# A change to a kernel

A Trainium2 kernel in raw Bass. Each change is traced through the code before it is run; then its result is given, and at the end why.

## The inputs

From the reference program:

~~~python
D_MODEL = 1024
BATCH = 1
SEQ = 512
DEPTH = 2
N_MIXERS = 4
F32 = jnp.float32
ROPE_THETA = 10000.0
DEEPNORM_ALPHA = (2.0 * DEPTH) ** 0.25
DEEPNORM_BETA = (8.0 * DEPTH) ** -0.25
LN_EPS = 1e-5
NEG_INF = -1e30
D_FF = ((8 * D_MODEL + 3 * 256 - 1) // (3 * 256)) * 256
RWKV_HEAD_DIM = 64
RWKV_HEADS = D_MODEL // RWKV_HEAD_DIM
RWKV_LORA_DECAY = 64
RWKV_LORA_ICLR = 64
RWKV_LORA_GATE = 128
RWKV_GN_EPS = 64e-5
GDN_HEAD_DIM = 128
GDN_HEADS = D_MODEL // GDN_HEAD_DIM
GDN_CONV = 4
GDN_CHUNK = 64
GDN_QKV = 3 * GDN_HEADS * GDN_HEAD_DIM
GDN_PROJ = 4 * GDN_HEADS * GDN_HEAD_DIM + 2 * GDN_HEADS
DIFF_HEADS = 8
DIFF_HEAD_DIM = D_MODEL // (2 * DIFF_HEADS)
ATTN_Q_BLOCK = 128
SWA_HEAD_DIM = 64
SWA_Q_HEADS = D_MODEL // SWA_HEAD_DIM
SWA_KV_HEADS = SWA_Q_HEADS // 8
SWA_WINDOW = 128
SWA_QKV = (SWA_Q_HEADS + 2 * SWA_KV_HEADS) * SWA_HEAD_DIM
D_MIX = D_MODEL
MLA_HEADS = 4
MLA_NOPE = 128
MLA_ROPE = 64
MLA_V = 128
Q_LORA = 384
KV_LORA = 256
ROPE_BASE = 10000.0
def setup_inputs(seed=0):
    out = dict(first_inputs(seed))
    for name, value in second_inputs(seed + 1).items():
        if name != "x":
            out[name + "_2"] = value
    return out
def setup_inputs(seed=0):
    import zlib
    import numpy as np
    out = dict(_drawn_inputs(seed))
    spreads = {}
    factors = {'rwkv_w1': 8.0,
     'rwkv_w2': 8.0,
     'rwkv_a0': 6.042,
     'rwkv_k_k': 3.654,
     'rwkv_gn_g': 8.0,
     'rwkv_gn_b': 8.0,
     'gdn_norm_g': 8.0,
     'g_qn_2': 8.0,
     'g_kvn_2': 8.0,
     's_pool_2': 8.0,
     'b_mconv_2': 8.0,
     'b_i_2': 41.834,
     'g_mh_2': 8.0,
     'b_fconv_2': 8.0}
    for name, (base, spread) in spreads.items():
        noise = np.random.default_rng([zlib.crc32(name.encode()), seed]).standard_normal(out[name].shape)
        drawn = base * np.exp(spread * noise) if base else spread * noise
        out[name] = jnp.asarray(drawn.astype(out[name].dtype))
    for name, factor in factors.items():
        out[name] = (out[name] * factor).astype(out[name].dtype)
    return out
~~~

## The kernel

This version passes the check below. Parts that the changes do not touch are left out, as marked.

~~~python
from contextlib import ExitStack
import concourse.bass as bass
import numpy as np
from concourse import mybir
F32 = mybir.dt.float32
F32R = mybir.dt.float32r
U32 = mybir.dt.uint32
ALU = mybir.AluOpType
ACT = mybir.ActivationFunctionType
AX_X = mybir.AxisListType.X
ds = bass.ds
P = 128
T = 512
D = 1024
KD = D // P
FF = 2816
KF = FF // P
C = 128
NC = T // C
# ... lines 20 to 42 left out
    spread8 = np.zeros((P, 8 * P))
# ... lines 44 to 61 left out
    at, where = 0, {}
# ... lines 63 to 67 left out
class Core:
# ... lines 69 to 73 left out
        self.const_sb = self.sb("const", [P, CONST_KEPT])
# ... lines 75 to 78 left out
        self.ps = ctx.enter_context(nc.psum_tensor("ps", [P, 8, 512], F32))
        self.col_at = {}
        self.n_cols = 0
        self.used = []
# ... lines 83 to 97 left out
        at = int(n * KD * T)
        if (at, dims) not in self.views:
# ... lines 100 to 102 left out
    def rounded_tiles(self, n, tiles=KD):
        return [self.rounded(n + k // KD, min(KD, tiles - k // KD * KD), T)[:, k % KD] for k in range(tiles)]
    def const(self, name, rows=P):
        at, n = CONST_AT[name]
        return self.const_sb[0:rows, at:at + n]
    def col(self, name, k=0, n=1):
        at = self.col_at[name] + k
        return self.cols[:, at:at + n]
    def semaphores(self, *names):
        self.count += 1
        for s in self.older:
            self.nc.release_semaphore(s)
        self.older, self.used = self.used, [self.nc.alloc_semaphore(f"{n}_{self.count}") for n in names]
        return self.used
    def clear_before(self, sp):
        for s in self.older:
            sp.sem_clear(s)
# ... lines 120 to 123 left out
            def _(sp):
                self.clear_before(sp)
CONST_KEPT = CONST_AT["cos"][0]
def turn_rows(core, loads, groups, extra_loads=(), clear=True):
    nc = core.nc
    rows = core.slot(8, len(groups), P)
    loaded, turned, copied = core.semaphores("rows_loaded", "rows_turned", "columns_copied")
    plan = []
    for g, group in enumerate(groups):
        at = 0
        first = core.n_cols
# ... lines 135 to 143 left out
        def _(sp):
            core.clear_before(sp)
            for dst, src in loads:
                sp.dma_start(dst, src).then_inc(loaded, 16)
            for g, at, n, view in plan:
                sp.dma_start(rows[at:at + n, g, :], view).then_inc(loaded, 16)
        @block.tensor
        def _(pe):
            pe.wait_ge(loaded, 16 * (len(plan) + len(loads)))
            for g, (first, n) in enumerate(groups):
                if g >= 2:
                    pe.wait_ge(copied, g - 1)
                nc.tensor.transpose(core.ps[:, g % 2, 0:n], rows[0:n, g, :],
                                    core.const("ident", n)[:, 0:n]).then_inc(turned, 1)
        @block.vector
        def _(dve):
            for g, (first, n) in enumerate(groups):
                dve.wait_ge(turned, g + 1)
                nc.vector.tensor_copy(core.cols[:, first:first + n], core.ps[:, g % 2, 0:n]).then_inc(copied, 1)
def load_x(core, x_dram):
    nc = core.nc
    rows = core.slot(0, 4, D)
    loaded, turned, copied = core.semaphores("x_loaded", "x_turned", "x_copied")
    with nc.Block() as block:
        @block.sync
        def _(sp):
            core.clear_before(sp)
            sp.dma_start(rows, x_dram.rearrange("o (a p) d -> p (o a) d", p=P)).then_inc(loaded, 16)
# ... lines 172 to 182 left out
        def _(dve):
            for k in range(KD):
                dve.wait_ge(turned, k + 1)
                nc.vector.tensor_copy(core.x[:, k], core.ps[:, k % 2]).then_inc(copied, 1)
# ... lines 187 to 198 left out
    last = nc.vector.tensor_scalar(acc, rows[:, 0], core.cond[:, 0:1], None, ALU.mult)
    for k in range(1, KD):
        dve.drain()
        last = nc.vector.scalar_tensor_tensor(acc, rows[:, k], core.cond[:, k:k + 1], acc, ALU.mult, ALU.add)
    return last
def modulation(core, layer, ada_w, blocks):
    nc = core.nc
    W = 512
    U = 2
    ring = core.slot(0, U, KD, W)
    acc = core.slot(4, U, W)
    loaded = core.semaphores("loaded_0", "loaded_1", "weighed", "summed", "cond_ready", "sums_done")
    weighed, summed, cond_ready, sums_done = loaded[2:]
# ... lines 212 to 214 left out
        def _(sp):
            core.clear_before(sp)
            for s in range(U):
                sp.dma_start(ring[:, s], view[:, :, s * W:(s + 1) * W]).then_inc(loaded[s], 16)
            with sp.Fori(1, blocks // U) as i:
                for s in range(U):
                    sp.wait_ge(weighed, (i - 1) * U + s + 1)
                    sp.dma_start(ring[:, s], view[:, :, ds(i * (U * W) + s * W, W)]).then_inc(loaded[s], 16)
        @block.scalar
        def _(act):
            nc.scalar.activation(core.cond[:], core.col("c", 0, KD), ACT.Silu).then_inc(cond_ready, 1)
# ... lines 226 to 249 left out
        self.layer, self.first, self.width, self.rounds = layer, first, width, rounds
        self.view = ada_w[layer].rearrange("(k p) n -> p k n", p=P)
        self.ring, self.acc = core.slot(ring_at, 2, KD, width), core.slot(acc_at, 2, width)
def layer_norm(core, gain, bias, summed=True):
    nc = core.nc
    z = core.x
    mean, rstd = core.stats[:, 0], core.stats[:, 1]
    square = core.slot(9, 2, T)
    (mean_summed, centred, squared, square_used, var_summed, root_ready, normed) = core.semaphores(
        "mean_summed", "centred", "squared", "square_used", "var_summed", "root_ready", "normed")
    with nc.Block() as block:
        @block.sync
        def _(sp):
            core.clear_before(sp)
# ... lines 264 to 277 left out
        def _(act):
            squares(core, act, square, centred, square_used, squared)
            act.wait_ge(var_summed, 1)
            nc.scalar.activation(rstd, rstd, ACT.Sqrt).then_inc(root_ready, 1)
            for k in range(KD):
                act.wait_ge(normed, k + 1)
                nc.scalar.activation(core.x[:, k], z[:, k], ACT.Identity, bias=core.col(bias, k), scale=core.col(gain, k))
# ... lines 285 to 298 left out
def squares(core, act, square, centred, square_used, squared, between=None):
# ... lines 300 to 306 left out
def modulate(core, layer, half, u, shifted=None):
# ... lines 308 to 312 left out
        def _(sp):
            core.clear_before(sp)
# ... lines 315 to 324 left out
def linear(core, weight, tiles, kt, rhs, ring, vector=None, scalar=None, U=2, parts=1, width=P):
# ... lines 326 to 328 left out
    loaded, done, freed = sems[:U], sems[U], sems[U + 1]
    assert tiles % U == 0
    n = tiles // U
    def drain(eng, each):
        with eng.Fori(0, n) as i:
            for s in range(U):
                eng.wait_ge(done, i * U + (U + s + 1))
                each(eng, i * U + s, [core.ps[:, s * parts + q] for q in range(parts)], s).then_inc(freed, 1)
    with nc.Block() as block:
        @block.sync
        def _(sp):
            core.clear_before(sp)
            with sp.Fori(0, n) as i:
                for s in range(U):
                    sp.wait_ge(done, i * U + (s + 1))
                    for q in range(parts):
                        sp.dma_start(ring[:, s * parts + q], weight(i * U + s, q)).then_inc(loaded[s], 16)
# ... lines 346 to 360 left out
            def _(dve):
                drain(dve, vector)
        if scalar is not None:
            @block.scalar
            def _(act):
                drain(act, scalar)
def columns(w, j, n=P):
    return w[:, ds(j * P, n)].rearrange("(k p) m -> p k m", p=P)
def products(core, tiles, kt, weight, rhs, ring_at, vector=None, scalar=None, make=None, parts=1, accumulate=False,
             U=4, extra=(), feed=None, split=True, twice=(), norm=None, square_at=None, sums=None, ride=None):
# ... lines 371 to 383 left out
    loaded = sems[:U]
# ... lines 385 to 389 left out
        mean, rstd = core.stats[:, 0], core.stats[:, 1]
# ... lines 391 to 427 left out
    with nc.Block() as block:
# ... lines 429 to 507 left out
        def _(act):
            if norm is not None:
# ... lines 510 to 516 left out
                for k in range(KD + 1):
                    if k < KD:
                        act.wait_ge(normed, k + 1)
                        nc.scalar.activation(core.x[:, k], core.x[:, k], ACT.Identity, bias=core.col(bias, k),
                                             scale=core.col(gain, k)).then_inc(scaled, 1)
# ... lines 522 to 584 left out
def residual(core, layer, half, w, rhs, ring_at, kt=KD, parts=1):
# ... lines 586 to 607 left out
def feed_forward(core, layer, norm, w_in, w_out, gate_first=True, conv=None, ride=None):
    nc = core.nc
    gq = 0 if gate_first else 1
    gate = core.stats
    h = core.slot(4.5, KF, T)
    def activate(act, j, banks, s, more):
# ... lines 614 to 616 left out
        else:
            act.wait_ge(convolved, j + 1)
            nc.scalar.activation(gate[:, s], gate[:, s], ACT.Silu,
                                 bias=core.cols[:, ds(j + conv[1], 1)]).then_inc(gated, 1)
# ... lines 621 to 634 left out
    residual(core, layer, 1, w_out, (h, core.rounded_tiles(0, KF), core.rounded_tiles(4.5, KF)), 7.25, kt=KF // 2, parts=2)
HR = 16
DECAY = float(np.exp(-0.5))
def rwkv_projections(core, A):
    nc = core.nc
    u, xx = core.slot(0, KD, T), core.slot(1, KD, T)
    mix = core.slot(2, 2, KD, T)
    rkv = core.slot(5, 3 * KD, T)
# ... lines 643 to 649 stand in the diff
        return nc.vector.scalar_tensor_tensor(mix[:, i % 2 if i > 2 else 0, k], xx[:, k], core.col("mu", i * KD + k), u[:, k],
                                              ALU.mult, ALU.add)
    loaded, mixed, summed = core.semaphores("lora_loaded", "mixed", "inner_summed")
    rank = {3: 64, 4: 64, 5: 128}
    with nc.Block() as block:
        @block.sync
        def _(sp):
            core.clear_before(sp)
            for i, name in ((3, "rwkv_w1"), (4, "rwkv_a1"), (5, "rwkv_g1")):
                sp.dma_start(down[i], A[name].rearrange("o (k p) m -> p (o k) m", p=P)).then_inc(loaded, 16)
            for i, name in ((3, "rwkv_w2"), (4, "rwkv_a2")):
                sp.dma_start(up[i], A[name].rearrange("o r n -> (o r) n")).then_inc(loaded, 16)
        @block.vector
        def _(dve):
            for i in (3, 4, 5):
                if i == 5:
                    dve.wait_ge(summed, 1)
                for k in range(KD):
                    lerp(dve, i, k).then_inc(mixed, 1)
        @block.tensor
        def _(pe):
            pe.wait_ge(loaded, 80)
            for i in (3, 4, 5):
                for k in range(KD):
                    pe.wait_ge(mixed, (i - 3) * KD + k + 1)
                    last = nc.tensor.matmul(core.ps[0:rank[i], i], down[i][:, k], mix[:, i % 2, k],
                                            start=k == 0, stop=k == KD - 1)
                last.then_inc(summed, 1)
        @block.scalar
        def _(act):
            for i, f in ((3, ACT.Tanh), (4, ACT.Identity), (5, ACT.Sigmoid)):
                act.wait_ge(summed, i - 2)
                nc.scalar.activation(inner[0:rank[i], i - 3], core.ps[0:rank[i], i], f)
    for m, name in enumerate("rkv"):
        products(core, KD, KD,
                 lambda j, q: A["rwkv_w_rkv"][0, m, :, ds(j * P, P)].rearrange("(k p) m -> p k m", p=P),
                 (mix[:, 0], core.rounded_tiles(3), core.rounded_tiles(2)), 8,
# ... lines 687 to 726 stand in the diff
    with nc.Block() as block:
        @block.sync
        def _(sp):
# ... lines 730 to 735 stand in the diff
            act.wait_ge(floored, 1)
            nc.scalar.activation(rows, rows, ACT.Sqrt).then_inc(rooted, 1)
            act.wait_ge(running, 1)
            act.wait_ge(bonus_summed, 1)
            nc.scalar.activation(t3, lw, ACT.Exp).then_inc(risen, 1)
            nc.scalar.activation(t4, lw, ACT.Exp, scale=-1.0).then_inc(fallen, 1)
            nc.scalar.activation(first[:], mid[:], ACT.Exp, scale=-1.0)
# ... lines 743 to 753 stand in the diff
                    pe.wait_ge(kk_done, i - 3)
                nc.tensor.matmul(core.ps[:, i % 4], core.const("spread16", HR)[:, i * P:(i + 1) * P], rows, start=True,
                                 stop=True).then_inc(spread, 1)
            for i in range(KD):
                pe.wait_ge(product, i + 1)
                last = nc.tensor.matmul(core.ps[0:HR, 4], core.const("heads16")[:, i * HR:(i + 1) * HR], t3[:, i],
                                        start=i == 0, stop=i == KD - 1)
            last.then_inc(bonus_summed, 1)
        @block.vector
# ... lines 763 to 768 stand in the diff
            dve.wait_ge(head_summed, 1)
            nc.vector.tensor_scalar(rows, core.ps[0:HR, 5], 1e-6, None, ALU.add).then_inc(floored, 1)
            dve.drain()
            nc.vector.tensor_tensor(k, k, t4, ALU.mult)
            dve.wait_ge(rooted, 1)
            nc.vector.reciprocal(rows, rows).then_inc(inverted, 1)
# ... lines 775 to 807 left out
def rwkv_chunks(core):
    nc = core.nc
    R, Aa, B, K, V = (core.slot(n, KD, T) for n in (5, 2, 1, 6, 7))
    HT = KD // 2
# ... lines 812 to 817 left out
    turned = core.slot(8, 2, 3, HT * C)
# ... lines 819 to 821 left out
    S = core.stats[:].rearrange("p a t -> p (a t)")[:, 0:KD * 64].rearrange("p (k v) -> p k v", k=KD)
# ... lines 823 to 829 left out
    ident = core.const("ident")
# ... lines 831 to 843 left out
        def _(sp):
            core.clear_before(sp)
# ... lines 846 to 1043 left out
        nc.vector.tensor_tensor(four(XT, g), core.const("ident").unsqueeze(1).to_broadcast([P, 4, C]), four(XT, g),
                                ALU.subtract).then_inc(seed_sb, 1)
# ... lines 1046 to 1065 left out
def rwkv_output(core, A):
# ... lines 1067 to 1069 left out
    sq = core.slot(4, 2, T)
    rows = core.slot(4, 4, T)[0:HR, 2]
# ... lines 1072 to 1078 left out
        def _(sp):
            core.clear_before(sp)
            sp.dma_start(g2, A["rwkv_g2"].rearrange("o r n -> (o r) n")).then_inc(loaded, 16)
# ... lines 1082 to 1107 left out
        def _(act):
            for k in range(KD):
                act.wait_ge(centred, k + 1)
                if k >= 2:
                    act.wait_ge(var_summed, k - 1)
                nc.scalar.activation(sq[:, k % 2], y[:, k], ACT.Square).then_inc(squared, 1)
            act.wait_ge(floored, 1)
            nc.scalar.activation(rows, rows, ACT.Sqrt).then_inc(rooted, 1)
# ... lines 1116 to 1143 left out
HG = 8
# ... lines 1145 to 1149 left out
        last = nc.vector.scalar_tensor_tensor(tmp[:, back:T], ps[:, 0:T - back], tap(taps - 1 - back), tmp[:, back:T],
                                              ALU.mult, ALU.add)
    return last
def gdn_projections(core, A):
# ... lines 1154 to 1165 left out
    def activate(act, j, banks, s, more):
        convolved, freed = more
        act.wait_ge(convolved, j + 1)
        return nc.scalar.activation(flat(qkv[:, ds(j, 1)]), tmp[:, s % 2], ACT.Silu)
    products(core, 3 * KD, KD, lambda j, q: columns(w, j), (u, high, low), 8, vector=convolve, scalar=activate,
# ... lines 1171 to 1184 stand in the diff
            core.clear_before(sp)
            sp.dma_start(wg, w[:, 4 * D:4 * D + 2 * HG].rearrange("(k p) m -> p k m", p=P)).then_inc(loaded, 16)
            sp.dma_start(alog, A["gdn_a_log"].rearrange("o h -> h o")).then_inc(loaded, 16)
# ... lines 1188 to 1219 stand in the diff
            dve.wait_ge(loaded, 48)
# ... lines 1221 to 1226 stand in the diff
            dve.drain()
            nc.vector.tensor_scalar(g, g, alog, -1.0, ALU.mult, ALU.mult)
            dve.drain()
            nc.vector.tensor_tensor_scan(gc, core.const("carry", HG), g, 0.0, ALU.mult, ALU.add).then_inc(cum, 1)
# ... lines 1231 to 1296 stand in the diff
    def tile8(slot, quarter):
        return core.area[:, slot, quarter * 1024:(quarter + 1) * 1024].rearrange("p (h t) -> p h t", h=HG)
    kq = core.slot(5, HG, 2, C)
    k_c, k_left = tile8(5, 2), tile8(5, 3)
    k_old, v_beta = core.slot(6, 2, HG, C), core.slot(6.5, 2, HG, C)
    left_t, upto = core.slot(7, 2, HG, C), core.slot(7.5, 2, HG, C)
    XT, X, W = core.slot(8, 2, HG, C), tile8(8, 2), tile8(8, 3)
    strict, Z = tile8(9, 0), tile8(9, 1)
    S = core.stats[:].rearrange("p a t -> p (a t)").rearrange("p (h t) -> p h t", h=HG)
    total = core.total[:, 0:2 * HG].rearrange("p (s h) -> p s h", s=2)
    beta, gc, rise, fall = (core.gate_rows[:, i] for i in range(4))
    ident = core.const("ident")
    G = 2
    (staged, spread, differ, decayed, ready, gram_ps, gram_sb, left_ps, left_sb, seed_sb, x_ps, x_sb, w_ps, w_sb, xw_ps,
     x_new, xt_ps, xt_sb, xt_last_ps, xt_last, z_ps, z_sb, u_ps, u_sb, s_ps, s_new, o_ps, o_sb) = core.semaphores(
        "staged", "spread", "differ", "decayed", "ready", "gram_ps", "gram_sb", "left_ps", "left_sb", "seed_sb", "x_ps",
        "x_sb", "w_ps", "w_sb", "xw_ps", "x_new", "xt_ps", "xt_sb", "xt_last_ps", "xt_last", "z_ps", "z_sb", "u_ps",
        "u_sb", "s_ps", "s_new", "o_ps", "o_sb")
    inverse = (seed_sb, x_ps, x_sb, w_ps, w_sb, xw_ps, x_new, xt_ps, xt_sb, xt_last_ps, xt_last)
    def steps(eng, front, tail):
        front(0, 0, None)
        with eng.Fori(0, NC // 2 - 1) as i:
            front(i * 2 + 1, 1, (i * 2, 0))
            front(i * 2 + 2, 0, (i * 2 + 1, 1))
        front(NC - 1, 1, (NC - 2, 0))
        tail(NC - 1, 1)
    def pair(b):
        return core.ps[:, b:b + 2].rearrange("p b (h t) -> p (b h) t", h=4)
    def chunk(t, c):
        return t[:, :, ds(c * C, C)]
    with nc.Block() as block:
        @block.sync
        def _(sp):
            core.clear_before(sp)
# ... lines 1331 to 1340 left out
        def _(pe):
# ... lines 1342 to 1364 left out
                    last = nc.tensor.matmul(out(h), left_t[:, s, h], Z[:, h], start=True, stop=True)
                last.then_inc(s_ps, 1)
            def front(n, s, before):
                if before is not None:
                    pe.wait_ge(xt_last, n * G)
                for i, rows in enumerate((gc, beta, rise, fall)):
                    if i == 3:
                        pe.wait_ge(differ, n + 1)
                    for h in range(HG):
                        last = nc.tensor.matmul(core.ps[:, 2 * (i % 3) + h // 4, (h % 4) * C:(h % 4 + 1) * C],
                                                core.const("spread8", HG)[:, h * P:(h + 1) * P], rows[:, ds(n * C, C)],
                                                start=True, stop=True)
                    last.then_inc(spread, 1)
                if before is not None:
                    z_products(*before)
                pe.wait_ge(ready, n + 1)
                pe.wait_ge(staged, n + 1)
                for h in range(HG):
                    bank = core.ps[:, h // 2, (h % 2) * 2 * C:(h % 2 + 1) * 2 * C]
# ... lines 1384 to 1436 left out
        def _(dve):
            nc.vector.memset(S, 0.0).then_inc(s_new, 1)
            dve.drain()
            def new_state(n, s):
                dve.wait_ge(s_ps, n + 1)
                nc.vector.tensor_tensor(S, S, total[:, s].unsqueeze(2).to_broadcast([P, HG, C]), ALU.mult)
                dve.drain()
                nc.vector.tensor_tensor(S, S, pair(6), ALU.add).then_inc(s_new, 1)
            def front(n, s, before):
                dve.wait_ge(spread, n * 4 + 1)
                for h in range(HG):
                    last = nc.vector.tensor_scalar(upto[:, s, h], pair(0)[:, h], core.gate_cols[:, ds(n * HG + h, 1)], 0.0,
                                                   ALU.subtract, ALU.min)
                last.then_inc(differ, 1)
                dve.wait_ge(spread, n * 4 + 2)
                nc.vector.tensor_tensor(kq[:, :, 0], chunk(k, n), pair(2), ALU.mult)
                nc.vector.tensor_tensor(v_beta[:, s], chunk(v, n), pair(2), ALU.mult)
                dve.drain()
                dve.wait_ge(spread, n * 4 + 3)
                nc.vector.scalar_tensor_tensor(k_old[:, s], kq[:, :, 0], -1.0, pair(4), ALU.mult, ALU.mult)
                nc.vector.tensor_copy(total[:, s], pair(4)[:, :, C - 1])
                dve.wait_ge(staged, n + 1)
                nc.vector.tensor_tensor(chunk(q, n), chunk(q, n), pair(4), ALU.mult)
# ... lines 1460 to 1469 stand in the diff
                    here = slice(2 * b, 2 * b + 2)
                    nc.vector.tensor_tensor(strict[:, here], grams[:, :, 0], strict[:, here], ALU.mult)
                    nc.vector.tensor_tensor(upto[:, s, here], grams[:, :, 1], upto[:, s, here], ALU.mult).then_inc(gram_sb, 1)
                dve.drain()
                invert_start(core, dve, n, G, lambda g: four(strict, g), XT[:, s], *inverse)
                for lev in range(len(LEVELS)):
                    if before is not None and lev == 4:
                        new_state(*before)
# ... lines 1478 to 1500 stand in the diff
REST = LAT + ROPE
# ... lines 1502 to 1505 left out
def layer_projections(core, A, layer):
# ... lines 1507 to 1509 left out
    U = NPROJ // 2
    def feed(sp, ring, loaded, done):
        for j in range(NPROJ):
            if j >= U:
                sp.wait_ge(done, j + 1)
            to, into = ring[:, j % U], loaded[j % U]
# ... lines 1516 to 1525 left out
    at, n = CONST_AT[name]
    return core.slot(3, KD * T)[:, 3 * T + at - CONST_KEPT:3 * T + at - CONST_KEPT + n]
def heads_and_pool(core, A, layer):
# ... lines 1529 to 1536 left out
    sq = core.slot(9, 2, T)
    rstd = core.slot(9, KD, T)[:, 2:4]
    scale = float((NOPE + ROPE) ** -0.5)
# ... lines 1540 to 1542 left out
    wg = core.slot(4, KD * T)[:, 2304:2304 + KD * 2 * HM].rearrange("p (k m) -> p k m", k=KD)
    weights = core.slot(4, KD * T)[:, 2432:2432 + 6 * 64].rearrange("p (w k m) -> p w k m", w=3, k=2)
    bias = core.total[0:HM, 0:2]
    conv, mq, mk = core.slot(8, 2, T), core.slot(8, KD, T)[:, 2:4], core.slot(8, KD, T)[:, 4:6]
    mv = core.slot(8, KD * T)[:, 6 * T:6 * T + 4 * 256].rearrange("p (a n) -> p a n", a=4)
    li, xf, soft, B, F, M, floor = (core.m_rows[:, i] for i in range(7))
# ... lines 1549 to 1761 left out
def attentions(core):
# ... lines 1763 to 1774 left out
    sq, rstd = core.slot(4, KD, T)[:, 4:6], core.slot(4, KD, T)[:, 6:8]
# ... lines 1776 to 1782 left out
    with nc.Block() as block:
        @block.sync
        def _(sp):
            core.clear_before(sp)
# ... lines 1787 to 1825 left out
                nc.tensor.matmul(core.ps[0:HM, 7, a * P:T], core.const("pick8")[:, HG - 1 - h:HG - 1 - h + HM], g,
                                 start=n == 0, stop=n == len(items) - 1, skip_group_check=True).then_inc(m_used, 1)
            for h in range(HM):
                nc.tensor.matmul(core.ps[:, 2 + h], core.const("spread8", HM)[:, h * P:(h + 1) * P], M,
                                 start=True, stop=True).then_inc(m_peak_ps, 1)
# ... lines 1831 to 1881 left out
                nc.vector.tensor_tensor(w[:, a * P:(a + 1) * P], w[:, a * P:(a + 1) * P], core.const("upto"), ALU.mult)
# ... lines 1883 to 1925 left out
        def _(act):
            def rise(n):
                end = (items[n][1] + 1) * P
                top, total = (small[:, 3 * (n % 2) + i:3 * (n % 2) + i + 1] for i in range(2))
# ... lines 1930 to 1932 left out
            def m_rise(n):
                a = items[n][1]
                act.wait_ge(m_differ, n + 1)
                nc.scalar.activation(weight[:, n % 2, a * P:T], weight[:, n % 2, a * P:T], ACT.Exp,
                                     scale=-1.0).then_inc(m_risen, 1)
# ... lines 1938 to 1961 left out
def store_output(core, out):
    nc = core.nc
    rows = core.slot(0, 4, D)
    turned, copied, stored = core.semaphores("turned", "copied", "stored")
    with nc.Block() as block:
        @block.sync
        def _(sp):
            core.clear_before(sp)
            for a in range(4):
                sp.wait_ge(copied, 2 * (a + 1))
                sp.dma_start(out[0, a * P:(a + 1) * P, :], rows[:, a]).then_inc(stored, 16)
            sp.wait_ge(stored, 64)
# ... lines 1974 to 1985 left out
        def _(dve):
            for n in range(8):
                dve.wait_ge(turned, n + 1)
                nc.vector.tensor_copy(rows[:, n // 2, (n % 2) * 512:(n % 2 + 1) * 512], core.ps[:, n % 4]).then_inc(copied, 1)
def network(nc, A, const, out, stop=None):
    with ExitStack() as ctx:
        core = Core(nc, ctx, const)
        core.lora_inner = core.sb("lora_inner", [P, 3, T])
# ... lines 1994 to 2000 stand in the diff
            return ap.rearrange(pattern, **sizes)
        def vec(name, layer=0):
# ... lines 2003 to 2029 left out
        core.m_rows = core.slot(6, KD, T)[0:HM]
# ... lines 2031 to 2057 left out
        def _(sp):
            core.clear_before(sp)
        @block.vector
        def _(dve):
            nc.vector.tensor_scalar(core.one_less_k_a[:], core.col("k_a", 0, KD), -1.0, 1.0, ALU.mult, ALU.add)
_OUTS = [((1, T, D), "float32")]
def kernel(**inputs):
# ... lines 2065 to 2067 left out
    arrays, A = {}, {}
# ... lines 2069 to 2073 left out
        A[name] = nc.dram_tensor(f"in_{name}_dram", a.shape, mybir.dt.from_np(a.dtype), kind="ExternalInput").ap()
    arrays["const_dram"] = CONST
    const = nc.dram_tensor("const_dram", CONST.shape, F32, kind="ExternalInput").ap()
# ... lines 2077 to 2081 left out
~~~

## The check

Each version is built for the chip and then run in the instruction-level simulator with its race detector on. The run must end, and the outputs must be finite and agree with the reference within bounds. A version can fail by a data race, a semaphore race, a deadlock, NaN or inf, wrong values, a read of memory that it has not written, or a refusal by the build. The simulator fills memory that was never written with NaN and refuses most reads of bytes that still belong to an earlier tile.

## Change 1, to the kernel above

~~~diff
--- before.py
+++ after.py
@@ -643,7 +643,7 @@
     lora = core.slot(4, 4096)
     down = {3: lora[:, 0:512].rearrange("p (k m) -> p k m", k=KD), 4: lora[:, 512:1024].rearrange("p (k m) -> p k m", k=KD),
             5: lora[:, 1024:2048].rearrange("p (k m) -> p k m", k=KD)}
-    up = {3: lora[0:64, 2048:3072], 4: lora[0:64, 3072:4096]}
+    up = core.lora_up = {3: lora[0:64, 2048:3072], 4: lora[0:64, 3072:4096]}
     inner = core.lora_inner
     modulate(core, 0, 0, u, xx)
     def lerp(dve, i, k):
@@ -687,40 +687,15 @@
                  scalar=lambda act, j, banks, s, more: nc.scalar.copy(flat(rkv[:, ds(j + m * KD, 1)]), banks[0]),
                  make=lambda dve, k: lerp(dve, m, k),
                  ride=Ride(core, 0, A["ada_w"], (m + 1) * 2 * KD, 256, 2, 7, 4) if m < 2 else None)
-    lw, a = core.slot(0, KD, T), core.slot(1, KD, T)
-    summed, taken = core.semaphores("outer_summed", "banks_taken")
-    with nc.Block() as block:
-        @block.sync
-        def _(sp):
-            core.clear_before(sp)
-        @block.tensor
-        def _(pe):
-            for n in range(2 * KD):
-                which, k = 3 + n // KD, n % KD
-                if n >= 4:
-                    pe.wait_ge(taken, n - 3)
-                nc.tensor.matmul(core.ps[:, n % 4], up[which][:, k * P:(k + 1) * P], inner[0:64, which - 3],
-                                 start=True, stop=True).then_inc(summed, 1)
-        @block.scalar
-        def _(act):
-            for n in range(2 * KD):
-                k = n % KD
-                act.wait_ge(summed, n + 1)
-                nc.scalar.activation((lw if n < KD else a)[:, k], core.ps[:, n % 4], ACT.Sigmoid,
-                                     bias=core.col("w0" if n < KD else "a0", k)).then_inc(taken, 1)
-        @block.vector
-        def _(dve):
-            dve.wait_ge(taken, KD)
-            nc.vector.tensor_scalar(lw, lw, -DECAY, None, ALU.mult)
 def rwkv_decays(core):
     nc = core.nc
     lw, a, r, k, kk = (core.slot(n, KD, T) for n in (0, 1, 5, 6, 2))
     t3, t4 = core.slot(3, KD, T), core.slot(4, KD, T)
     mid, first, ends = core.mid, core.first, core.ends
     rows = core.bonus[:]
-    (k_scaled, squared, head_summed, floored, rooted, inverted, spread, kk_done, product, bonus_summed, running, risen,
+    (outer_summed, taken, k_scaled, squared, head_summed, floored, rooted, inverted, spread, kk_done, product, bonus_summed, running, risen,
      fallen, ends_risen) = core.semaphores(
-        "k_scaled", "squared", "head_summed", "floored", "rooted", "inverted", "spread", "kk_done", "bonus_product",
+        "outer_summed", "banks_taken", "k_scaled", "squared", "head_summed", "floored", "rooted", "inverted", "spread", "kk_done", "bonus_product",
         "bonus_summed", "running_sums", "risen", "fallen", "ends_risen")
     def by_chunk(t):
         return t.rearrange("p k (c t) -> p (k c) t", c=NC)
@@ -730,6 +705,10 @@
             core.clear_before(sp)
         @block.scalar
         def _(act):
+            for n in range(2 * KD):
+                act.wait_ge(outer_summed, n + 1)
+                nc.scalar.activation((a if n < KD else lw)[:, n % KD], core.ps[:, n % 4], ACT.Sigmoid,
+                                     bias=core.col("a0" if n < KD else "w0", n % KD)).then_inc(taken, 1)
             for i in range(KD):
                 act.wait_ge(k_scaled, i + 1)
                 nc.scalar.activation(t3[:, i], kk[:, i], ACT.Square).then_inc(squared, 1)
@@ -743,11 +722,18 @@
             nc.scalar.activation(ends[:], ends[:], ACT.Exp).then_inc(ends_risen, 1)
         @block.tensor
         def _(pe):
+            for n in range(2 * KD):
+                which, at = 4 - n // KD, n % KD
+                if n >= 4:
+                    pe.wait_ge(taken, n - 3)
+                nc.tensor.matmul(core.ps[:, n % 4], core.lora_up[which][:, at * P:(at + 1) * P],
+                                 core.lora_inner[0:64, which - 3], start=True, stop=True).then_inc(outer_summed, 1)
             for i in range(KD):
                 pe.wait_ge(squared, i + 1)
                 last = nc.tensor.matmul(core.ps[0:HR, 5], core.const("heads16")[:, i * HR:(i + 1) * HR], t3[:, i],
                                         start=i == 0, stop=i == KD - 1)
             last.then_inc(head_summed, 1)
+            pe.wait_ge(taken, 2 * KD)
             pe.wait_ge(inverted, 1)
             for i in range(KD):
                 if i >= 4:
@@ -763,6 +749,8 @@
         def _(dve):
             for i in range(KD):
                 nc.vector.tensor_scalar(kk[:, i], k[:, i], core.col("k_k", i), None, ALU.mult).then_inc(k_scaled, 1)
+            dve.wait_ge(taken, 2 * KD)
+            nc.vector.tensor_scalar(lw, lw, -DECAY, None, ALU.mult)
             for i in range(KD):
                 nc.vector.tensor_scalar(t4[:, i], a[:, i], core.col("k_a", i), core.one_less_k_a[:, i:i + 1],
                                         ALU.mult, ALU.add)
@@ -1171,14 +1159,22 @@
              make=modulated(core, 1, 0, u), extra=("convolved",), norm=("ln_g01", "ln_b01"), square_at=4)
     products(core, KD, KD, lambda j, q: w[:, ds(j * P + 3 * D, P)].rearrange("(k p) m -> p k m", p=P), (u, high, low), 8,
              scalar=lambda act, j, banks, s, more: nc.scalar.activation(flat(z[:, ds(j, 1)]), banks[0], ACT.Silu), split=False)
+def gdn_gates(core, A):
+    nc = core.nc
+    u, q, k = (core.slot(n, KD, T) for n in (0, 1, 2))
+    w = A["gdn_w_in"].rearrange("o k n -> (o k) n")
     wg = core.slot(5, KD, 2 * HG)
     small = core.slot(6, 2, 4)
     alog, dt = small[0:HG, 0, 0:1], small[0:HG, 1, 0:1]
     tmp = core.slot(7, 4, T)
     x, soft, pos, g = (tmp[0:HG, i] for i in range(4))
     beta, gc, rise, fall = (core.gate_rows[:, i] for i in range(4))
-    loaded, summed, shifted, softened, powered, cum, gates_done, turned = core.semaphores(
-        "gates_loaded", "gates_summed", "shifted", "softened", "powered", "cumulated", "gates_done", "turned")
+    q_norm, k_norm = core.norm_rows[:, 0], core.norm_rows[:, 1]
+    sq = core.slot(9, 2, T)
+    (loaded, summed, shifted, softened, powered, cum, turned, squared, square_used, floored, rooted, beta_ready,
+     inverted) = core.semaphores(
+        "gates_loaded", "gates_summed", "shifted", "softened", "powered", "cumulated", "turned", "squared", "square_used",
+        "floored", "rooted", "beta_ready", "inverted")
     with nc.Block() as block:
         @block.sync
         def _(sp):
@@ -1188,32 +1184,51 @@
             sp.dma_start(dt, A["gdn_dt_bias"].rearrange("o h -> h o")).then_inc(loaded, 16)
         @block.tensor
         def _(pe):
+            def norms(i):
+                for h in range(HG):
+                    pe.wait_ge(squared, i * HG + h + 1)
+                    nc.tensor.matmul(core.ps[0:HG, 3 + i], core.const("pick8")[:, HG - 1 - h:2 * HG - 1 - h],
+                                     sq[:, h % 2], start=h == 0, stop=h == HG - 1).then_inc(square_used, 1)
+            norms(0)
             pe.wait_ge(loaded, 48)
-            for q in range(2):
-                for k in range(KD):
-                    last = nc.tensor.matmul(core.ps[0:HG, q], wg[:, k, q * HG:(q + 1) * HG], u[:, k],
-                                            start=k == 0, stop=k == KD - 1)
-            last.then_inc(summed, 1)
+            for i in (1, 0):
+                for at in range(KD):
+                    last = nc.tensor.matmul(core.ps[0:HG, i], wg[:, at, i * HG:(i + 1) * HG], u[:, at],
+                                            start=at == 0, stop=at == KD - 1)
+                last.then_inc(summed, 1)
+            norms(1)
             pe.wait_ge(cum, 1)
-            for c in range(NC):
-                last = nc.tensor.transpose(core.ps[:, 2, c * HG:(c + 1) * HG], gc[:, c * C:(c + 1) * C],
-                                           core.const("ident", HG)[:, 0:HG])
+            pe.wait_ge(inverted, 1)
+            for i, rows in enumerate((gc, k_norm)):
+                for c in range(NC):
+                    last = nc.tensor.transpose(core.ps[:, 5 + i, c * HG:(c + 1) * HG], rows[:, c * C:(c + 1) * C],
+                                               core.const("ident", HG)[:, 0:HG])
             last.then_inc(turned, 1)
         @block.scalar
         def _(act):
-            act.wait_ge(summed, 1)
-            nc.scalar.activation(beta, core.ps[0:HG, 0], ACT.Sigmoid)
-            act.wait_ge(loaded, 48)
-            nc.scalar.activation(alog, alog, ACT.Exp)
-            act.wait_ge(shifted, 1)
-            nc.scalar.activation(soft, x, ACT.Abs)
-            act.drain()
-            nc.scalar.activation(soft, soft, ACT.Exp, scale=-1.0)
-            act.drain()
-            nc.scalar.activation(soft, soft, ACT.Ln, bias=1.0).then_inc(softened, 1)
+            for i, t in enumerate((k, q)):
+                for h in range(HG):
+                    at = i * HG + h
+                    if at >= 2:
+                        act.wait_ge(square_used, at - 1)
+                    nc.scalar.activation(sq[:, at % 2], t[:, h], ACT.Square).then_inc(squared, 1)
+                if i == 0:
+                    act.wait_ge(loaded, 48)
+                    nc.scalar.activation(alog, alog, ACT.Exp)
+                    act.wait_ge(shifted, 1)
+                    nc.scalar.activation(soft, x, ACT.Abs)
+                    act.drain()
+                    nc.scalar.activation(soft, soft, ACT.Exp, scale=-1.0)
+                    act.drain()
+                    nc.scalar.activation(soft, soft, ACT.Ln, bias=1.0).then_inc(softened, 1)
             act.wait_ge(cum, 2)
             nc.scalar.activation(rise, gc, ACT.Exp)
             nc.scalar.activation(fall, fall, ACT.Exp).then_inc(powered, 1)
+            act.wait_ge(summed, 2)
+            nc.scalar.activation(beta, core.ps[0:HG, 0], ACT.Sigmoid).then_inc(beta_ready, 1)
+            for i, rows in enumerate((k_norm, q_norm)):
+                act.wait_ge(floored, i + 1)
+                nc.scalar.activation(rows, rows, ACT.Sqrt).then_inc(rooted, 1)
         @block.vector
         def _(dve):
             dve.wait_ge(summed, 1)
@@ -1221,6 +1236,8 @@
             nc.vector.tensor_scalar(x, core.ps[0:HG, 1], dt, None, ALU.add).then_inc(shifted, 1)
             dve.drain()
             nc.vector.tensor_scalar(pos, x, 0.0, None, ALU.max)
+            dve.wait_ge(square_used, HG)
+            nc.vector.tensor_scalar(k_norm, core.ps[0:HG, 3], 1e-6, None, ALU.add).then_inc(floored, 1)
             dve.wait_ge(softened, 1)
             dve.drain()
             nc.vector.tensor_tensor(g, pos, soft, ALU.add)
@@ -1231,66 +1248,67 @@
             dve.drain()
             g3, f3 = (t.rearrange("p (c t) -> p c t", c=NC) for t in (gc, fall))
             nc.vector.tensor_tensor(f3, g3[:, :, C - 1:C].to_broadcast([HG, NC, C]), g3, ALU.subtract).then_inc(cum, 1)
+            dve.wait_ge(square_used, 2 * HG)
+            nc.vector.tensor_scalar(q_norm, core.ps[0:HG, 4], 1e-6, float(P), ALU.add, ALU.mult).then_inc(floored, 1)
+            dve.wait_ge(rooted, 1)
+            nc.vector.reciprocal(k_norm, k_norm).then_inc(inverted, 1)
+            dve.wait_ge(rooted, 2)
+            nc.vector.reciprocal(q_norm, q_norm)
+            dve.drain()
+            dve.wait_ge(beta_ready, 1)
+            nc.vector.tensor_tensor(beta, beta, k_norm, ALU.mult)
+            dve.wait_ge(powered, 1)
+            nc.vector.tensor_tensor(fall, fall, k_norm, ALU.mult)
             dve.wait_ge(turned, 1)
-            nc.vector.tensor_copy(core.gate_cols[:], core.ps[:, 2, 0:NC * HG])
-def head_norms(core, pairs, eps, mean):
-    nc = core.nc
+            nc.vector.tensor_copy(core.gate_cols[:], core.ps[:, 5, 0:NC * HG])
+            nc.vector.tensor_copy(core.norm_cols[:], core.ps[:, 6, 0:NC * HG])
+def gdn_output(core):
+    nc = core.nc
+    o, z = core.slot(0, KD, T), core.slot(4, KD, T)
+    q_norm, rows, q_square = (core.norm_rows[:, i] for i in range(3))
     sq = core.slot(9, 2, T)
-    squared, summed, floored, rooted = core.semaphores("squared", "summed", "floored", "rooted")
+    squared, summed, floored, rooted, inverted, spread, used = core.semaphores(
+        "squared", "summed", "floored", "rooted", "inverted", "spread", "used")
     with nc.Block() as block:
         @block.sync
         def _(sp):
             core.clear_before(sp)
         @block.scalar
         def _(act):
-            for n, (t, rows) in enumerate(pairs):
-                for h in range(HG):
-                    at = n * HG + h
-                    if at >= 2:
-                        act.wait_ge(summed, at - 1)
-                    nc.scalar.activation(sq[:, at % 2], t[:, h], ACT.Square).then_inc(squared, 1)
-            for n, (t, rows) in enumerate(pairs):
-                act.wait_ge(floored, n + 1)
-                nc.scalar.activation(rows, rows, ACT.Sqrt).then_inc(rooted, 1)
+            for h in range(HG):
+                if h >= 2:
+                    act.wait_ge(summed, h - 1)
+                nc.scalar.activation(sq[:, h % 2], o[:, h], ACT.Square).then_inc(squared, 1)
+            act.wait_ge(floored, 1)
+            nc.scalar.activation(rows, rows, ACT.Sqrt).then_inc(rooted, 1)
         @block.tensor
         def _(pe):
-            for n in range(len(pairs)):
-                for h in range(HG):
-                    at = n * HG + h
-                    pe.wait_ge(squared, at + 1)
-                    nc.tensor.matmul(core.ps[0:HG, n], core.const("pick8")[:, HG - 1 - h:2 * HG - 1 - h], sq[:, at % 2],
-                                     start=h == 0, stop=h == HG - 1).then_inc(summed, 1)
+            for h in range(HG):
+                pe.wait_ge(squared, h + 1)
+                nc.tensor.matmul(core.ps[0:HG, 4], core.const("pick8")[:, HG - 1 - h:2 * HG - 1 - h], sq[:, h % 2],
+                                 start=h == 0, stop=h == HG - 1).then_inc(summed, 1)
+            pe.wait_ge(inverted, 1)
+            for h in range(HG):
+                if h >= 4:
+                    pe.wait_ge(used, h - 3)
+                nc.tensor.matmul(core.ps[:, h % 4], core.const("spread8", HG)[:, h * P:(h + 1) * P], rows,
+                                 start=True, stop=True).then_inc(spread, 1)
         @block.vector
         def _(dve):
-            for n, (t, rows) in enumerate(pairs):
-                dve.wait_ge(summed, (n + 1) * HG)
-                nc.vector.tensor_scalar(rows, core.ps[0:HG, n], mean, eps, ALU.mult, ALU.add).then_inc(floored, 1)
-            for n, (t, rows) in enumerate(pairs):
-                dve.wait_ge(rooted, n + 1)
-                nc.vector.reciprocal(rows, rows)
-def spread_rows(core, jobs):
-    nc = core.nc
-    spread, used = core.semaphores("spread", "used")
-    with nc.Block() as block:
-        @block.sync
-        def _(sp):
-            core.clear_before(sp)
-        @block.tensor
-        def _(pe):
-            for n, (rows, use) in enumerate(jobs):
-                for h in range(HG):
-                    at = n * HG + h
-                    if at >= 4:
-                        pe.wait_ge(used, at - 3)
-                    nc.tensor.matmul(core.ps[:, at % 4], core.const("spread8", HG)[:, h * P:(h + 1) * P], rows,
-                                     start=True, stop=True).then_inc(spread, 1)
-        @block.vector
-        def _(dve):
-            for n, (rows, use) in enumerate(jobs):
-                for h in range(HG):
-                    at = n * HG + h
-                    dve.wait_ge(spread, at + 1)
-                    use(dve, h, core.ps[:, at % 4]).then_inc(used, 1)
+            nc.vector.tensor_tensor(q_square, q_norm, q_norm, ALU.mult)
+            for h in range(HG):
+                nc.vector.scalar_tensor_tensor(z[:, h], z[:, h], core.col("norm_g"), o[:, h], ALU.mult, ALU.mult)
+            dve.wait_ge(summed, HG)
+            nc.vector.scalar_tensor_tensor(rows, core.ps[0:HG, 4], 1.0 / P, q_square, ALU.mult, ALU.mult)
+            dve.drain()
+            nc.vector.tensor_scalar(rows, rows, 1e-6, None, ALU.add).then_inc(floored, 1)
+            dve.wait_ge(rooted, 1)
+            nc.vector.reciprocal(rows, rows)
+            dve.drain()
+            nc.vector.tensor_tensor(rows, rows, q_norm, ALU.mult).then_inc(inverted, 1)
+            for h in range(HG):
+                dve.wait_ge(spread, h + 1)
+                nc.vector.tensor_tensor(o[:, h], z[:, h], core.ps[:, h % 4], ALU.mult).then_inc(used, 1)
 def gdn_chunks(core):
     nc = core.nc
     q, k, v, o = (core.slot(n, KD, T) for n in (1, 2, 3, 0))
@@ -1460,10 +1478,11 @@
                 dve.wait_ge(spread, n * 4 + 4)
                 nc.vector.tensor_tensor(k_left, chunk(k, n), pair(0), ALU.mult).then_inc(ready, 1)
                 dve.wait_ge(decayed, n + 1)
-                nc.vector.tensor_tensor(strict, upto[:, s], core.const("upper").unsqueeze(1).to_broadcast([P, HG, C]), ALU.mult)
-                dve.drain()
-                nc.vector.tensor_tensor(upto[:, s], upto[:, s], core.const("upto").unsqueeze(1).to_broadcast([P, HG, C]), ALU.mult)
-                dve.drain()
+                for mask, to in (("upper", strict), ("upto", upto[:, s])):
+                    for h in range(HG):
+                        nc.vector.scalar_tensor_tensor(to[:, h], upto[:, s, h], core.norm_cols[:, ds(n * HG + h, 1)],
+                                                       core.const(mask), ALU.mult, ALU.mult)
+                    dve.drain()
                 for b in range(4):
                     dve.wait_ge(gram_ps, n * 4 + (b + 1))
                     grams = core.ps[:, b].rearrange("p (h w t) -> p h w t", h=2, w=2)
@@ -1478,23 +1497,12 @@
                     invert_update(core, dve, n, G, lev, X, XT[:, s], W, *inverse)
             steps(dve, front, new_state)
 def gdn_mixer(core, A):
-    nc = core.nc
     gdn_projections(core, A)
-    q, k, o, z = (core.slot(n, KD, T) for n in (1, 2, 0, 4))
-    head_norms(core, [(q, core.norm_rows[:, 0]), (k, core.norm_rows[:, 1])], 1e-6, 1.0)
-    spread_rows(core, [
-        (core.norm_rows[:, 0], lambda dve, h, bank: nc.vector.scalar_tensor_tensor(
-            q[:, h], q[:, h], float(P) ** -0.5, bank, ALU.mult, ALU.mult)),
-        (core.norm_rows[:, 1], lambda dve, h, bank: nc.vector.tensor_tensor(k[:, h], k[:, h], bank, ALU.mult))])
+    gdn_gates(core, A)
     gdn_chunks(core)
-    head_norms(core, [(o, core.norm_rows[:, 0])], 1e-6, 1.0 / P)
-    def gate(dve, h, bank):
-        nc.vector.scalar_tensor_tensor(o[:, h], o[:, h], core.col("norm_g"), z[:, h], ALU.mult, ALU.mult)
-        dve.drain()
-        return nc.vector.tensor_tensor(o[:, h], o[:, h], bank, ALU.mult)
-    spread_rows(core, [(core.norm_rows[:, 0], gate)])
+    gdn_output(core)
     residual(core, 1, 0, A["gdn_w_out"].rearrange("o k n -> (o k) n"),
-             (o, core.rounded_tiles(2), core.rounded_tiles(0)), 8)
+             (core.slot(0, KD, T), core.rounded_tiles(2), core.rounded_tiles(0)), 8)
 Q_LORA, KV_LORA, NOPE, ROPE, HM = 384, 256, 128, 64, 4
 KQ, KKV = Q_LORA // P, KV_LORA // P
 LAT = Q_LORA + KV_LORA
@@ -1994,7 +2002,7 @@
         core.mid, core.first, core.ends = (core.sb(n, [P, KD * NC]) for n in ("mid", "first", "ends"))
         core.bonus = core.sb("bonus", [HR, T])
         core.gate_rows = core.slot(9, KD, T)[0:HG, 4:8]
-        core.gate_cols, core.total = core.first, core.mid
+        core.gate_cols, core.norm_cols, core.total = core.first, core.ends, core.mid
         core.norm_rows = core.lora_inner[0:HG]
         core.one_less_k_a = core.sb("one_less_k_a", [P, KD])
         def rows(ap, pattern, **sizes):
~~~

### Trace

**Step 1. The hunks in order.**
- rwkv_projections: `up` also becomes `core.lora_up`, in slot 4 at 2048:4096.
- The outer LoRA block goes. Its 16 matmuls (banks 0-3), its sigmoids and the `-DECAY` scaling move into `rwkv_decays`, with `outer_summed` and `taken`.
- `gdn_gates` is split off. It adds square sums of k (bank 3) and q (bank 4), roots and reciprocals in `norm_rows`, products into `beta` and `fall`, and transposes into banks 5 and 6.
- `head_norms` and `spread_rows` give way to `gdn_output` (bank 4, then banks 0-3).
- `gdn_chunks`: the masks are also multiplied by `norm_cols`.
- `gdn_mixer` calls the new functions. `norm_cols` is `core.ends`.

**Step 2. Does `lora_up` survive until its reader?**
The rides of m = 0 and 1 put their accumulator at slot 4, 2*256 = 512 floats, below 2048. `t4` covers slot 4, but its first write follows `dve.wait_ge(taken, 2 * KD)`, hence all 16 matmuls. `lw` and `a` are slots 0 and 1, whose old contents were used by earlier blocks. The bytes are safe.

**Step 3. The decay handshake.**
n=0: PE writes bank 0 with `which=4` and ACT writes `a[:,0]` with bias a0. n=4: PE waits `taken` 1, so bank 0 has been read. n=8: `which=3`, at=0, `lw[:,0]`, bias w0, after `taken` 5. n=15: bank 3 after `taken` 12. Weights and biases pair correctly.

ACT starts its squares only after the sixteenth sigmoid. PE waits for `squared` only after its sixteenth matmul. DVE issues all eight `k_scaled` before waiting `taken` 16. No cycle forms. The spread matmuls return to banks 0-3 behind `pe.wait_ge(taken, 2 * KD)`.

**Step 4. Is the scaled `lw` read too early?**
After `lw * -DECAY` come the `t4` loop, `rows`, and then `dve.drain()`. The running sums are in omitted lines after that drain. ACT reads `lw` only after `running`. The printed order closes this.

**Step 5. The waits of `gdn_gates`.**
ACT squares k: at=0 and 1 are free, at=2 waits `square_used` 1, and at=7 waits 6. PE runs `norms(0)`, then `loaded` 48, then i=1 into bank 1 (`summed` 1), then i=0 into bank 0 (`summed` 2).

DVE takes `summed` 1 and gives `shifted`. It then needs `square_used` 8, already reached without ACT's later work. ACT gives `softened`, then squares q: at=8 waits 7, at=15 waits 14. DVE gives both `cum` counts, waits `square_used` 16, and gives `floored` 2. ACT passes `cum` 2, `powered`, `summed` 2 and `beta_ready`, then the two roots. `inverted` releases the transposes and `turned` follows. No wait lacks its increment.

**Step 6. Banks and memory there.**
DVE reads bank 3 after its eighth matmul, while PE is on banks 0 or 4. It reads bank 4 after 16 uses. `sq` is slot 9 tiles 0-1 and `gate_rows` are tiles 4-7. `norm_rows` has three rows of 512, so index 2 is in bounds. `norm_cols` has KD*NC = 32 columns, and HG*NC = 32. The write at c*8+h matches the read at n*8+h. `beta` and `fall` are multiplied after the reciprocal of k, a drain, and `beta_ready` or `powered`.

**Step 7. Does the factoring of q come out?**
`q_norm` = 1/sqrt(128*(sum q² + 1e-6)), which is the old scale 128^-0.5 times the old norm. The chunk output is linear in q for each token. `gdn_output` forms mean(o²)*q_norm² + 1e-6, inverts the root and multiplies by `q_norm`. That equals normalising the scaled output, epsilon included.

**Step 8. Does the factoring of k come out?**
Let r_s = `k_norm` and K the raw key. The exact update is U_t = b_t*(v_t − rise_t r_t K_t S − Σ r_t r_s (K_t·K_s) decay U_s).
- `kq[:, :, 0]` = K_t * pair(2), and pair(2) now spreads b_t*r_t. Right.
- `k_old` = −kq*rise. Right.
- The masks: `upto` comes from pair(0) minus `gate_cols`, so the partition is the source s. The factor r_s from `norm_cols` fits both `strict` and `upto`.
- `k_left` = K * (fall*r_s). Right.
- `nc.vector.tensor_tensor(v_beta[:, s], chunk(v, n), pair(2), ALU.mult)` is unchanged and now gives v_t*b_t*r_t. The exact term is v_t*b_t.

**Step 9. Could another scaling of U make that v term right?**
Take U' = r*U. Then v*b*r would be right, but `k_old` would need b*r_t², while `upto` and `k_left` would need no r_s. They have it.

A homogeneity test agrees. Multiply one token's raw key by c, so r becomes r/c. `kq`, `k_old`, `k_left` and both masked grams stay as they were, while `v_beta` becomes 1/c of itself. Normalised keys must not react this way. The exact operands of the grams are omitted, but raw k is the operand that the column factors presume.

The output norm cancels only a factor common to the whole sum. Here r_s differs per source token and head, and the epsilon of 1e-6 sees the altered size too. Layer 1's mixer output is finite and wrong.

**Step 10. `gdn_output`.**
PE fills bank 4, DVE reads it after `summed` 8, and h=4 returns to bank 0 after `used` 1. `z` is read at the end behind drains.

`q_square` is written first and read after eight other DVE instructions and `dve.wait_ge(summed, HG)`, with no drain. That wait counts PE's increments only. The Trainium skill's Vector page says that DRAIN does not make a same-engine read-after-write safe but that one intervening DVE op removes the stale read. Eight stand here, so the value would be current. A strict detector could still report it. This remains a possible race.

**Step 11. The mask loops.**
Each `to[:, h]` is [P, C] with a [P, 1] scalar and a [P, C] constant, all in SBUF from partition 0. The `strict` pass is drained before `upto` is rewritten in place. Legal and ordered.

**Step 12. Weighing.**
The value error of step 8 occurs on every schedule. The missing drain of step 10 is only possible, though a detector would meet it before the comparison. The forecast is wrong values from `v_beta` carrying the key norm, with a data race on `q_square` as the next candidate.

Verdict before the run: it gives wrong values (chance of passing: 10 in 100).

### Result

The version failed with a data race.

~~~text
RaceCondition: Single-core race (core 0)
READ(lora_inner) without proper synchronization with prior op WRITE(lora_inner) which is DVE instruction #1488, but this READ is only synchronized with DVE instructions through #1487.
Prior Instruction I-10078 : DVE TensorTensor out=[dt.float32@lora_inner_set+1024:[[1536, 8], [1, 512]]] in=[dt.float32@lora_inner_set:[[1536, 8], [1, 512]], dt.float32@lora_inner_set:[[1536, 8], [1, 512]]] op=AluOpType.mult 
Current Instruction I-10088 : DVE TensorScalarPtr wait:S[summed_20]>=8 out=[dt.float32@lora_inner_set+512:[[1536, 8], [1, 512]]] in=[dt.float32@ps_set+2048:[[4096, 8], [1, 512]], 0.0078125, dt.float32@lora_inner_set+1024:[[1536, 8], [1, 512]]] op0=AluOpType.mult reverse0=False op1=AluOpType.mult reverse1=False apply_transpose=False is_tensor_scalar_addr=False is_scalar_tensor_tensor=True is_tensor_tensor_scan=False negate_second_output=False 
~~~

## Trying a fix

Step 10 found this race: #1488 writes `q_square` at offset 1024, the `summed_20` reader is synchronized only through #1487, and `summed` counts PE. A drain must intervene. Step 8's `v_beta` fault remains behind it, so `v` needs plain `beta` before `k_norm` enters that row.

~~~diff
--- before.py
+++ after.py
@@ -1162,5 +1162,5 @@
 def gdn_gates(core, A):
     nc = core.nc
-    u, q, k = (core.slot(n, KD, T) for n in (0, 1, 2))
+    u, q, k, v = (core.slot(n, KD, T) for n in (0, 1, 2, 3))
     w = A["gdn_w_in"].rearrange("o k n -> (o k) n")
     wg = core.slot(5, KD, 2 * HG)
@@ -1173,7 +1173,7 @@
     sq = core.slot(9, 2, T)
     (loaded, summed, shifted, softened, powered, cum, turned, squared, square_used, floored, rooted, beta_ready,
-     inverted) = core.semaphores(
+     inverted, beta_spread, beta_used) = core.semaphores(
         "gates_loaded", "gates_summed", "shifted", "softened", "powered", "cumulated", "turned", "squared", "square_used",
-        "floored", "rooted", "beta_ready", "inverted")
+        "floored", "rooted", "beta_ready", "inverted", "beta_spread", "beta_used")
     with nc.Block() as block:
         @block.sync
@@ -1205,4 +1205,10 @@
                                                core.const("ident", HG)[:, 0:HG])
             last.then_inc(turned, 1)
+            pe.wait_ge(beta_ready, 1)
+            for h in range(HG):
+                if h >= 2:
+                    pe.wait_ge(beta_used, h - 1)
+                nc.tensor.matmul(core.ps[:, 2 + 5 * (h % 2)], core.const("spread8", HG)[:, h * P:(h + 1) * P], beta,
+                                 start=True, stop=True).then_inc(beta_spread, 1)
         @block.scalar
         def _(act):
@@ -1257,4 +1263,7 @@
             dve.drain()
             dve.wait_ge(beta_ready, 1)
+            for h in range(HG):
+                dve.wait_ge(beta_spread, h + 1)
+                nc.vector.tensor_tensor(v[:, h], v[:, h], core.ps[:, 2 + 5 * (h % 2)], ALU.mult).then_inc(beta_used, 1)
             nc.vector.tensor_tensor(beta, beta, k_norm, ALU.mult)
             dve.wait_ge(powered, 1)
@@ -1300,4 +1309,5 @@
                 nc.vector.scalar_tensor_tensor(z[:, h], z[:, h], core.col("norm_g"), o[:, h], ALU.mult, ALU.mult)
             dve.wait_ge(summed, HG)
+            dve.drain()
             nc.vector.scalar_tensor_tensor(rows, core.ps[0:HG, 4], 1.0 / P, q_square, ALU.mult, ALU.mult)
             dve.drain()
@@ -1469,5 +1479,5 @@
                 dve.wait_ge(spread, n * 4 + 2)
                 nc.vector.tensor_tensor(kq[:, :, 0], chunk(k, n), pair(2), ALU.mult)
-                nc.vector.tensor_tensor(v_beta[:, s], chunk(v, n), pair(2), ALU.mult)
+                nc.vector.tensor_copy(v_beta[:, s], chunk(v, n))
                 dve.drain()
                 dve.wait_ge(spread, n * 4 + 3)
~~~

The drain orders the `q_square` write before its reader. Eight spreads through banks 2 and 7 multiply `v` by plain `beta`; the eighth `beta_spread` precedes the in-place change of `beta`, and no wait cycle forms. `v_beta` then copies the correct product. The risks are a left-out use of `v`, a left-out operand of the grams, and two more semaphores. Passing is likely. Chance of passing: 80 in 100.

The patched version passed the check.

The run confirms that the race report is gone and the outputs agree; the patched version was not run on a chip. The patch cures the fault. It gives up free issue after the `z` loop and adds eight spreads of `beta` in `gdn_gates`. No run tested the `v` hunks alone, so their need rests on step 8. "A drain must intervene" is too strong: a wait on the write's own increment would also order it.

## Why change 1 failed

The rule, which the message applies, is that issue order on DVE does not order a read after a write. A drain, or a wait that depends on the write, does. Before the change each `rows` value was formed from PSUM and constants alone, so that instruction had no second DVE result to wait for.

On a chip, the Trainium skill's page on VectorE perf modes reports that one intervening DVE op removes the stale same-engine read measured on trn2. Eight 512-element ops intervene here. By that page only the checker objects, which is stricter than the measurement. This code on a chip: not run.

The trace in hindsight. Step 10 found the pair and quoted the right lines, then used the chip's measured behaviour to say "the value would be current" and left the detector at "could still report it". Step 12 then called the race "only possible". The order is missing on every schedule. Race detection comes before the output comparison, as step 12 itself noted, so the data race should have ranked first. The code showed the habit: `gdn_output` drains between its other dependent DVE pairs, such as the write of `rows` and the `1e-6` add.

Steps 8 and 9 found a second fault: `v_beta` multiplied by a row that now carries the key norm. The algebra holds on the printed lines, but the failing run stopped before any comparison. The patched version mended both places together and agreed with the reference. No run had the drain alone, so whether the unmended `v_beta` would have failed the comparison is not shown.

To carry over. When a rewrite places a DVE result in scratch for a later DVE instruction, look for a drain or a wait that depends on that write. Intervening DVE ops, or a wait on a PE count that does not itself depend on the write, do not satisfy this checker, even where the chip measurement calls the read fresh.
